# Four-layer transformer trunk with several attention kinds and squared-ReLU feed-forward

A Trainium2 kernel in Tile, and a series of changes to it. Each change is traced through the code, then its result is given.

The kernel records its work as tasks in `Plan`, each with an engine, a cost and the tasks it waits on. `Plan` orders the tasks of each engine before anything is issued. Weights arrive by DMA as `raw` tiles, are split on ACT and DVE into F32R high and low parts, and meet activations split the same way in PE products that accumulate in PSUM. Every `product` is chained behind the one before it through `main[0]`, and tokens such as `raw`, `w`, `wk`, `acc` and `q` stand in the plan for contested slots. In the last layer the first four feed-forward groups feed Strassen forms built by `Sums`, `down_out` moves the residual to token order in `res`, and the results are added there. Tile adds the semaphores and hands a slot to a tile at its first write.

## The inputs

The reference program's inputs, by name, type and shape:

~~~text
x: float32 [1, 256, 1024]
positions: int32 [1, 256]
attn_norm_g: float32 [4, 1024]
mlp_norm_g: float32 [4, 1024]
diff_w_in: float32 [2, 1024, 3072]
diff_w_out: float32 [2, 1024, 1024]
diff_lam_q1: float32 [2, 64]
diff_lam_k1: float32 [2, 64]
diff_lam_q2: float32 [2, 64]
diff_lam_k2: float32 [2, 64]
diff_subln_g: float32 [2, 128]
moba_w_in: float32 [1, 1024, 3072]
moba_w_out: float32 [1, 1024, 1024]
swa_w_in: float32 [1, 1024, 1280]
swa_b_in: float32 [1, 1280]
swa_sinks: float32 [1, 16]
swa_w_out: float32 [1, 1024, 1024]
mlp_w_up: float32 [4, 1024, 4096]
mlp_w_down: float32 [4, 4096, 1024]
final_norm_g: float32 [1024]
~~~

## The kernel

This version passes the check below. Parts that the changes do not touch are left out, as marked.

~~~python
import math
from contextlib import ExitStack
import numpy as np
import concourse.bass as bass
import concourse.tile as tile
from concourse import bass_isa, mybir
from concourse._compat import with_exitstack
from concourse.masks import make_identity
F32 = mybir.dt.float32
F32R = mybir.dt.float32r
I32 = mybir.dt.int32
AF = mybir.ActivationFunctionType
OP = mybir.AluOpType
AX = mybir.AxisListType
P = 128
D = 1024
S = 256
NT = S // P
DEPTH = 4
FF = 4096
HD = 64
EPS = 1e-6
THETA = 500000.0
NEG = -1.0e38
WARM = 8
RAW = 4
SPLIT = 3
TRIES = 8
SOON = 4.5
SHORT = 0.6
LESS = 2.0
WAY = 0.6
MARGIN = 56
OWN = 0.08
MOVE = (1.82, 1.95)
LATE = 4.0
ASIDE = ((0, 2), (0, 1, 2, 3, 4, 5), ())
EARLIER = {702: 0.7, 2508: 7.4, 2574: -1.3, 2675: -2.1, 4095: -0.9,
           4105: -5.225, 4107: -23.3, 4167: -3.1, 4176: 4, 4179: -7.9, 4180: 10.7, 4196: -23.9, 4270: 0.9, 4296: -7.5,
           4306: -5.2, 4309: -1.1, 4443: -7.1, 6439: -150, 6441: -150, 7311: 2.4}
def f(ap):
    return ap.bitcast(F32)
class Task:
    def __init__(self, engine, cost, do, after, lag, rank, take, order, name):
        self.lag, self.rank, self.order, self.name, self.ways = lag, rank, order, name, {engine: (cost, do)}
        self.after, self.take, self.gives, self.done = [x for x in after if x is not None], take or {}, [], 0.0
def after(x, engine):
    return x.lag if x.engine != engine else OWN if engine in ("DVE", "ACT") else 0.0
class Plan:
    def __init__(self, room):
        self.tasks, self.room, self.now, self.named = [], room, None, 0
    def add(self, engine, cost, do, after=(), lag=None, rank=1, take=None, named=True):
        lag = {"PE": 0.2, "POOL": 0.08}.get(engine, 0.13) if lag is None else lag
        t = Task(engine, cost, do, after, lag, rank, take, len(self.tasks), self.named if named else None)
        self.tasks.append(t)
        self.named += named
        return t
    def give(self, name, tasks, holder, i=0):
        back = [name, holder, i, len(tasks)]
        for t in tasks:
            t.gives.append(back)
    def forth(self, key):
        tokens = {k: [(0.0, x) for x in ids] for k, ids in self.room.items()}
        waits, ready, free, given = [len(t.after) for t in self.tasks], {}, {}, {}
        self.progress = 0.0
        def open_(t):
# ... lines 67 to 73 left out
        for _ in self.tasks:
# ... lines 75 to 112 left out
            for x in t.before:
                waits[x.order] -= 1
                if not waits[x.order]:
                    open_(x)
        return max(free.values())
    def back(self, last):
        waits, ready, free, held = [len(t.before) for t in self.tasks], {}, {}, [0.0] * len(self.tasks)
        for t in self.tasks:
            if not t.before:
                ready.setdefault(t.engine, []).append(t)
        for _ in self.tasks:
# ... lines 124 to 133 left out
            for x in t.after:
                held[x.order] = max(held[x.order], free[t.engine] + after(x, t.engine))
                waits[x.order] -= 1
                if not waits[x.order]:
                    ready.setdefault(x.engine, []).append(x)
    def first_key(self, t):
# ... lines 140 to 161 left out
class Ordered:
    def __init__(self, tc, engine):
        self.tc, self.engine = tc, engine
    def __getattr__(self, name):
# ... lines 166 to 170 left out
def trunk(ctx: ExitStack, tc: tile.TileContext, xT, gains, lams, swa_row, fng, weights, out):
    nc = tc.nc
    V, A, G, T = (Ordered(tc, x) for x in (nc.vector, nc.scalar, nc.gpsimd, nc.tensor))
    cst = ctx.enter_context(tc.tile_pool(name="cst", bufs=1))
    tiny = ctx.enter_context(tc.tile_pool(name="tiny", bufs=2))
    sb = ctx.enter_context(tc.tile_pool(name="sb", bufs=2))
    ps = ctx.enter_context(tc.tile_pool(name="ps", bufs=4, space=bass.MemoryType.PSUM))
    def bank(name, i=0):
        j = plan.now.got["wk"][i] if plan.now else 0
        return ps.tile([P, 512], F32, tag=f"wk{j}", name=name, bufs=1)
    def two_banks(name):
        return ps.tile([P, 2, 512], F32, tag="acc", name=name, bufs=2)
    def room(j, shape, name, dt=F32):
        return sb.tile(shape, dt, tag=f"slot{j}", name=name, bufs=1)
    def r3(n):
        return lambda t: t.rearrange("p (a b) -> p a b", a=n)
# ... lines 187 to 189 left out
    def act(n, do, after=(), more=0.0, **kw):
        return add("ACT", 0.105 + 0.00083 * n + more, do, after, **kw)
    def dve(n, do, after=(), more=0.0, **kw):
        return add("DVE", 0.072 + 0.00104 * n + more, do, after, **kw)
    PSUM, SCALED, SUMMED = -0.04, 0.09, 0.19
# ... lines 195 to 200 left out
    def on_dve(o, x, scale):
        V.tensor_scalar(o, x, scale, None, op0=OP.mult)
    def pe(cost, do, after=(), rank=1, **kw):
        return add("PE", cost, do, after, rank=rank, **kw)
    main = [None, 0.0]
    def product(cost, do, after, take=None, named=True):
        main[0] = t = pe(cost, do, [*after, main[0]], 2, take=take, named=named)
        main[1] += cost
        t.done = main[1]
        return t
# ... lines 211 to 214 left out
    def mm3(o, lh, ll, rh, rl, start, stop):
        matmul(o, lh, rh, start, False)
        matmul(o, lh, rl, False, False)
        matmul(o, ll, rh, False, stop)
    class Piece:
        def __init__(self, i, parts=1, loads=None, cuts=(0, 1024, 2048), split=True):
            self.i, self.hi, self.lo = i, [], []
            self.cuts, self.tiles = cuts, {}
            load = loads or []
            for h in range(len(load), parts):
                load.append(add("DMA", 3.2 / parts, lambda h=h: self.load(h, parts), load[-1:], lag=2.0,
                                take={"raw": 1} if h == 0 else None, named=h == 0))
            self.got = [load[(hi - 1) * parts // 2048] for hi in cuts[1:]]
            self.loaded = load[0]
            if split:
                self.split(self.got)
                give("raw", self.lo[-1:], load[0])
        def split(self, got):
            self.hi, self.lo = [], []
            for h, (lo, hi) in enumerate(zip(self.cuts, self.cuts[1:])):
                a = act(hi - lo, lambda h=h: self.high(h), [got[h], *self.hi[-1:]], take={"w": 1} if h == 0 else None, rank=3)
                b = dve(hi - lo, lambda h=h: self.low(h), [a], rank=3)
                self.hi.append(a)
                self.lo.append(b)
        def load(self, h, parts):
            if h == 0:
                j = plan.now.got["raw"][0]
                self.tiles["raw"] = sb.tile([P, 2048], F32, tag=f"raw{j}", name=f"raw{self.i}", bufs=1)
            s = slice(2048 * h // parts, 2048 * (h + 1) // parts)
            nc.sync.dma_start(self.tiles["raw"][:, s], weights[self.i, :, s])
        def high(self, h):
            if h == 0:
                j = plan.now.got["w"][0]
                for t in ("whi", "wlo"):
                    self.tiles[t] = sb.tile([P, 2048], F32R, tag=f"{t}{j}", name=f"{t}{self.i}", bufs=1)
            s = slice(*self.cuts[h:h + 2])
            A.activation(self.tiles["whi"][:, s], self.tiles["raw"][:, s], AF.Copy)
        def low(self, h):
            s = slice(*self.cuts[h:h + 2])
            V.tensor_tensor(self.tiles["wlo"][:, s], self.tiles["raw"][:, s], f(self.tiles["whi"][:, s]), op=OP.subtract)
        def at(self, w, n, k):
            return r3(n)(self.tiles[("whi", "wlo")[w]])[:, k]
        def ready(self, w, n, k):
            last = (k + 1) * 2048 // n
            return (self.hi, self.lo)[w][sum(c < last for c in self.cuts[1:])]
    class Form(Piece):
        def __init__(self, of, got, number):
            self.i, self.cuts, self.tiles, self.of = number, of.cuts, {}, of
            self.split(got)
        def high(self, h):
            self.tiles["raw"] = self.of.tiles["raw"]
            super().high(h)
# ... lines 267 to 272 left out
    def piece(**kw):
        pieces.append(Piece(len(pieces), **kw))
        return pieces[-1]
    def release(x):
        give("w", [main[0]], x.hi[0])
    hT = [cst.tile([P, 512], F32, name=f"hT{j}") for j in range(4)]
    xv = xT.rearrange("(b p) t -> p b t", p=P)
    gn = cst.tile([P, 2 * DEPTH * 8 + 2 + NT], F32, name="gn")
# ... lines 281 to 292 left out
    first_act = cst.tile([P, 1], F32, name="first_act")
# ... lines 294 to 296 left out
    ones = cst.tile([P, P], F32, name="ones")
    V.memset(ones, 1.0)
    minus_half = cst.tile([P, 2 * NT], F32, name="minus_half")
# ... lines 300 to 304 left out
    invt = cst.tile([P, NT, 8], F32, name="invt")
    for j in range(8):
        G.memset(invt[:, :, j:j + 1], float(inv[j]))
    ident = cst.tile([P, P], F32, name="ident")
    make_identity(nc, ident)
    causal = cst.tile([P, 3, P], F32, name="causal")
    band = cst.tile([P, 3, P], F32, name="band")
# ... lines 312 to 320 left out
    cc = cst.tile([P, NT, 16], F32, name="cc")
    sn = cst.tile([P, NT, 8], F32, name="sn")
    nsn = cst.tile([P, NT, 8], F32, name="nsn")
    nlam = cst.tile([P, 2 + MARGIN], F32, name="nlam")[:, :2]
    def rotary_tables():
# ... lines 326 to 330 left out
        posf = cst.tile([P, NT], F32, name="posf")
        small(lambda: G.tensor_copy(posf, posi))
        an = cst.tile([P, NT, 8], F32, name="an")
        lo = cst.tile([P, NT, 8], F32, name="an_lo")
        small(lambda: G.tensor_tensor(an, invt, posf[:, :, None].to_broadcast([P, NT, 8]), op=OP.mult))
        small(lambda: G.memset(lo, 0.0))
        q = cst.tile([P, NT, 8], F32, name="turns")
        part = cst.tile([P, NT, 8], F32, name="turns_part")
# ... lines 339 to 362 left out
        ab = cst.tile([P, NT, 8], F32, name="ab")
# ... lines 364 to 372 left out
    def lambdas(after):
        lam_init = [0.8 - 0.6 * math.exp(-0.3 * i) for i in (0, 3)]
        st = {}
        def load():
            st["lv"] = sb.tile([P, 4, 2, HD], F32, tag="y", name="lv")
            nc.sync.dma_start(st["lv"], bcast(lams, 8 * HD))
        def first():
            lp = st["lp"] = sb.tile([P, 2, 2, HD], F32, tag="ropea", name="lp", bufs=1)
            st["ls"] = cst.tile([P, 2, 2], F32, name="ls")
            V.tensor_tensor(lp, st["lv"][:, 0::2], st["lv"][:, 1::2], op=OP.mult)
            V.tensor_reduce(st["ls"], lp, axis=AX.X, op=OP.add)
        def last():
            V.tensor_tensor(nlam, st["ls"][:, 1], st["ls"][:, 0], op=OP.subtract)
            for s in range(2):
                V.tensor_scalar(nlam[:, s:s + 1], nlam[:, s:s + 1], -lam_init[s], None, op0=OP.add)
                V.tensor_scalar(sg[:, s:s + 1], sg[:, s:s + 1], 1.0 - lam_init[s], None, op0=OP.mult)
        a = add("DMA", 0.8, load, [after], lag=6.5)
        a = dve(512, first, [a], 0.2, rank=4)
        a = act(4, lambda: A.activation(st["ls"], st["ls"], AF.Exp), [a], 1.2, rank=4)
        return dve(0, last, [a], 0.4, rank=4)
    def rsqrt(y, x, n):
        t = tiny.tile([P, n], F32, tag="nw", name="nw", bufs=6)
        V.tensor_scalar(y.bitcast(I32), x.bitcast(I32), -0.5, 1597463007.0, op0=OP.mult, op1=OP.add)
        for _ in range(3):
            V.tensor_tensor(t, y, y, op=OP.mult)
            V.scalar_tensor_tensor(t, t, -0.5, x, op0=OP.mult, op1=OP.mult)
            V.scalar_tensor_tensor(y, t, 1.5, y, op0=OP.add, op1=OP.mult)
    norms = iter(range(100))
    class Normed:
        def __init__(self, gain):
            self.gain, self.both, self.acc = gain, [None] * 4, None
            self.x, self.r = (cst.tile([P, NT], F32, name=f"{x}{next(norms)}") for x in ("nx", "nr"))
            self.hi, self.lo, self.last = [None] * 8, [None] * 8, None
        def part(self, d, after, on_vector=False):
            j, b = d // 2, d % 2
            def high():
                if self.both[j] is None:
                    self.both[j] = sb.tile([P, 2, 2, S], F32R, tag=f"hg{j}", name=f"hg{j}", bufs=1)
                A.activation(self.both[j][:, b, 0], hT[j][:, S * b:S * b + S], AF.Copy, scale=self.gain[:, d:d + 1])
            def low():
                V.scalar_tensor_tensor(self.both[j][:, b, 1], hT[j][:, S * b:S * b + S], self.gain[:, d:d + 1],
                                       f(self.both[j][:, b, 0]), op0=OP.mult, op1=OP.subtract)
            def other_high():
                self.both[j] = sb.tile([P, 2, 2, S], F32R, tag=f"hg{j}", name=f"hg{j}", bufs=1)
# ... lines 417 to 422 left out
        def sum(self, j, after, rank=1):
            st = {}
            def square():
                if j == 0:
                    self.acc = sb.tile([P, 512], F32, tag="acc2", name="acc2", bufs=1)
                else:
                    st["sq"] = sb.tile([P, 512], F32, tag="sq", name="sq")
# ... lines 430 to 440 left out
        def row(self, rank=1):
            def do():
                self.s = sb.tile([P, S], F32, tag="rows", name="rows", bufs=1)
# ... lines 444 to 454 left out
        def column_by_products(self):
            x = self.x
            st = {}
            def do():
                st["p"] = bank("p_sum")
                for t in range(NT):
                    matmul(st["p"][:, P * t:P * t + P], self.acc[:, P * t:P * t + P], ones, True, True)
            def done():
                V.tensor_scalar(x, st["p"][:, :S].rearrange("p (t m) -> p t m", m=P)[:, :, 0], 1.0 / D, EPS,
                                op0=OP.mult, op1=OP.add)
            a = pe(0.45, do, [self.last], take={"wk": 1})
            z = dve(2, done, [a], 0.08)
            give("wk", [z], a)
            return x, z
        def factor(self, by_products):
            x, a = self.column_by_products() if by_products else self.column()
            if by_products:
                return add("POOL", 0.8, lambda: G.tensor_tensor(self.r, x, minus_half[:, :NT], op=OP.pow), [a])
            return dve(0, lambda: rsqrt(self.r, x, NT), [a], 1.8)
    PRODUCTS = ((0, 0), (1, 0), (0, 1))
    STEPS = (0.2267, 0.12)
    def proj(n, width):
        st, last = {}, []
        count = width // 256
        per = 8 // count
        for x in range(count):
            w = piece()
            last += projected(n, w, st, range(per * x, per * x + per), width)
            release(w)
        return (lambda t: st["p"][:, t, :width]), last[-NT:], last[0]
    def projected(n, w, st, ks, width=512, order=PRODUCTS):
        per, done = 2048 // width, []
        for at, (t, k, a, b) in enumerate((t, k, a, b) for k in ks for a, b in order for t in range(NT)):
            def do(t=t, k=k, a=a, b=b):
# ... lines 489 to 497 left out
        def load(y, h, parts, last):
            return add("DMA", 3.4 / parts, lambda: made[y].load(h, parts), last, lag=2.0, take={"raw": 1} if h == 0 else None)
# ... lines 500 to 524 left out
    def rope(x, nsub):
        ta = sb.tile([P, NT, nsub, 16], F32, tag="ropea", name="ropea", bufs=1)
        tb = sb.tile([P, NT, nsub, 16], F32, tag="ropeb", name="ropeb", bufs=1)
# ... lines 528 to 535 left out
    COLS = (slice(1, 1 + P), slice(1 + P, 1 + 3 * P))
    def scores(q, k, both, mask, sinks, sums_of, after, begin=None):
# ... lines 538 to 552 left out
        for c in range(2):
            for t, n in ((0, P), (1, S)):
                def least(c=c, t=t, n=n):
# ... lines 556 to 559 left out
                    if t == 0:
                        st["ns", c] = sb.tile([P, 7 * 64], F32, tag="ns", name="ns", bufs=2)
                        st["nm", c] = tiny.tile([P, NT], F32, tag="nm", name="nm", bufs=4)
# ... lines 563 to 590 left out
    class Keys:
        def __init__(self, both, after):
            self.tiles, self.both = [], both
            def clear():
                for x in range(2):
                    self.tiles.append(room(10 + x, [P, 2, 2, S], ("kpad", "kboth")[x], F32R))
                for t in self.tiles[:2 - both]:
                    for h, s in enumerate(HALVES):
                        G.memset(f(t[s, :, 1 - h, :]), 0.0)
            self.clear = add("POOL", 2.2 - 1.1 * both, clear, after)
    HALVES = [slice(HD * h, HD * h + HD) for h in range(2)]
# ... lines 602 to 614 left out
    class Queries:
        def __init__(self, both, src, after):
            p, a = turn(src, 2, after)
            def high():
                j = plan.now.got["q"][0]
                self.high = sb.tile([P, 2, S], F32R, tag=f"u{j - 2}", name="qh", bufs=1)
                self.both = room(j, [P, 2, 2, S], "qhl", F32R)
                A.activation(self.high, p(), AF.Copy, scale=0.125)
            def low():
                if not both:
                    V.scalar_tensor_tensor(self.both[:, 0], p(), 0.125, f(self.high), op0=OP.mult, op1=OP.subtract)
                    return
                for h, s in enumerate(HALVES):
                    V.scalar_tensor_tensor(self.both[s, :, h], p()[s], 0.125, f(self.high[s]), op0=OP.mult, op1=OP.subtract)
            def beside(copy):
                for h, s in enumerate(HALVES):
                    copy(self.both[HALVES[1 - h], :, h], f(self.high[s]))
            self.hi = act(512, high, [a], PSUM, take={"q": 1})
            lo = dve(1024 if both else 512, low, [self.hi], 0.29 * both)
            give("wk", [lo], a)
            self.ready = [lo, copied(512, beside, [self.hi])] if both else [lo]
            self.of = lambda b: lambda: (self.high[:, b], self.both[:, b] if both else self.both[:, 0, b])
    def put_keys(keys, src, n, after):
        p, a = turn(src, n, [keys.clear, *after])
        def high():
            for h, s in enumerate(HALVES):
                A.activation(keys.tiles[0][s, :n, h, :], p()[s], AF.Copy)
        def low():
            for h, s in enumerate(HALVES):
                o = keys.tiles[1][HALVES[1 - h] if keys.both else s, :n, h, :]
                V.tensor_tensor(o, p()[s], f(keys.tiles[0][s, :n, h, :]), op=OP.subtract)
# ... lines 646 to 652 left out
    class Diff:
        def __init__(self, slot):
            self.slot, self.parts, self.l0, self.et, self.ready, self.turn = slot, [None] * 8, {}, {}, {}, {}
        def head(self, h, q, k, after):
            g, l1 = h // 2, {}
            def begin():
                if g not in self.l0:
                    self.l0[g] = tiny.tile([P, 2, NT], F32, tag="l0", name="l0", bufs=3)
                l1[0] = tiny.tile([P, NT], F32, tag="l", name="l", bufs=6)
            st, exps, first = scores(q, k, True, causal, None, lambda c: l1[0] if c else self.l0[g][:, h % 2], after, begin)
            def combine():
                c2 = tiny.tile([P, NT], F32, tag="c2", name="c2")
# ... lines 665 to 681 left out
        def pair(self, g, v, after):
            st = {}
            def values():
                p = st["p"] = bank("p_av")
                for h in range(2):
                    et = self.et[2 * g + h]
                    o = [p[:, S * h + P * t:S * h + P * t + P] for t in range(NT)]
                    matmul(o[0], et[:, 0:P], v(2 * g + h, 0), True, True)
                    matmul(o[1], et[:, P:2 * P], v(2 * g + h, 0), True, False)
                    matmul(o[1], et[:, 2 * P:3 * P], v(2 * g + h, 1), False, True)
            def squares():
                ss = st["ss"] = tiny.tile([P, 2 * NT], F32, tag="ss", name="ss")
                for t in range(2 * NT):
                    junk = sb.tile([P, P], F32, tag="junk", name="junk", bufs=1)
                    A.activation(junk, st["p"][:, P * t:P * t + P], AF.Square, accum_out=ss[:, t:t + 1])
            def means():
                l0 = self.l0[g][:, :, :].rearrange("p a b -> p (a b)")
                el = tiny.tile([P, 2 * NT], F32, tag="el", name="el")
                V.scalar_tensor_tensor(el, l0, EPS, l0, op0=OP.mult, op1=OP.mult)
                V.scalar_tensor_tensor(st["ss"], st["ss"], 1.0 / P, el, op0=OP.mult, op1=OP.add)
            def power():
                st["y"] = tiny.tile([P, 2 * NT], F32, tag="ry", name="ry")
                G.tensor_tensor(st["y"], st["ss"], minus_half, op=OP.pow)
            def scaled():
                st["o"] = sb.tile([P, 2 * NT, P], F32, tag="o", name="o")
                V.tensor_tensor(st["o"], st["p"].rearrange("p (t m) -> p t m", m=P),
                                st["y"][:, :, None].to_broadcast([P, 2 * NT, P]), op=OP.mult)
            def turns():
                st["q"] = bank("p_o")
                for t in range(2 * NT):
                    transpose(st["q"][:, P * t:P * t + P], st["o"][:, t, :])
            gain = sg[:, self.slot:self.slot + 1]
            def high():
                st["both"] = room(14 + g, [P, 2, 2, S], "oo", F32R)
                A.activation(st["both"][:, :, 0], r3(2)(st["q"]), AF.Copy, scale=gain)
            def low():
                V.scalar_tensor_tensor(st["both"][:, :, 1], r3(2)(st["q"]), gain, f(st["both"][:, :, 0]),
                                       op0=OP.mult, op1=OP.subtract)
# ... lines 720 to 734 left out
    class Heads:
        def __init__(self, mask, sinks):
            self.parts, self.mask, self.sinks, self.et, self.ready, self.turn = [None] * 8, mask, sinks, {}, {}, {}
        def head(self, b, q, k, after):
            st2 = {}
            def begin():
                st2["l"] = tiny.tile([P, 2, NT], F32, tag="l", name="l", bufs=6)
            st, exps, first = scores(q, k, True, self.mask, self.sinks and self.sinks(b), lambda c: st2["l"][:, c], after, begin)
            ends, a = [], None
            for c in range(2):
                def inverse(c=c):
                    if c == 0:
                        st2["rl"] = tiny.tile([P, 2, NT], F32, tag="rl2", name="rl2", bufs=4)
# ... lines 748 to 765 left out
            return first
        def pair(self, g, v, shared, after):
            st = {}
            def values():
                p = st["p"] = bank("p_av")
                o = r3(2)(p)
                for m, cols in ((0, slice(0, S)), (1, slice(P, S))):
                    k = slice(S * m, S * m + S - P * m)
                    for b in (None,) if shared else range(2):
                        for c in range(2):
                            r, et = slice(HD * c, HD * c + HD), self.et[g, c]
                            if shared:
                                matmul(o[r, :, cols], v(m, c), et[:, :, k], m == 0, m == 1)
                            else:
                                matmul(o[r, b, cols], v(m, 2 * (2 * g + b) + c), et[:, b, k], m + b == 0, m == 1)
            def high():
                st["both"] = room(14 + g, [P, 2, 2, S], "oo", F32R)
                A.activation(st["both"][:, :, 0], r3(2)(st["p"]), AF.Copy)
            def low():
                V.tensor_tensor(st["both"][:, :, 1], r3(2)(st["p"]), f(st["both"][:, :, 0]), op=OP.subtract)
# ... lines 786 to 841 left out
    def windowed(n, r, keys):
        st = {}
        def load():
            st["bias"] = room(8, [P, 1024], "bias")
            st["rest"] = room(9, [P, 512], "rest")
            nc.sync.dma_start(st["bias"], bcast(swa_row, 1024))
            nc.sync.dma_start(st["rest"][:, :272], bcast(swa_row[1024:1296], 272))
# ... lines 849 to 851 left out
        class Sinks:
            def __init__(self, b):
                self.b = b
            def __getitem__(self, c):
# ... lines 856 to 858 left out
        for c, (width, other, pairs) in enumerate(((512, S, (0,)), (256, 0, (1,)), (512, 0, (2, 3)))):
            p, last, begin = proj(n, width)
            got, tile = [], [lambda: room(0, [P, NT, 512], "vkq"), lambda: sb.tile([P, NT, S], F32, tag="o", name="qn"),
# ... lines 862 to 889 left out
    def joined(o, p, after):
        st = {}
        def cross():
            st["c"] = r3(2)(sb.tile([P, 512], F32, tag="cross", name="cross"))
            A.activation(st["c"], p()[..., S:], AF.Copy)
        a = act(512, cross, after, PSUM, rank=-1)
        return dve(512, lambda: V.tensor_tensor(o(), p()[..., :S], st["c"], op=OP.add), [a], 0.1, rank=-1)
    def out_proj(parts, n):
        banks, adds, begins = {}, [], []
        for g in range(4):
# ... lines 900 to 903 left out
            for a, d in order:
                def do(a=a, d=d, w=w, g=g):
# ... lines 906 to 908 left out
                    mm3(banks[d // 4][:, d // 2 % 2, S * (d % 2):S * (d % 2) + S], w.at(0, 2, a)[:, c], w.at(1, 2, a)[:, c],
                        x(0), x(1), g + a + d % 2 == 0, g + a == 4)
                t = product(0.36, do, [*parts[2 * g + a][:2], w.ready(0, 2, a), w.ready(1, 2, a)],
                            {"acc": 1} if g + a == 0 and d % 4 == 0 else None)
                if g + a == 0 and d % 4 == 0:
                    begins.append(t)
                if g == 3 and a and d % 4 == 3:
                    for j in (d // 2 - 1, d // 2):
                        s = dve(512, lambda j=j: V.tensor_tensor(hT[j], banks[j // 2][:, j % 2], hT[j], op=OP.add), [t],
                                rank=3)
                        adds.append(s)
                        n.part(2 * j, [s])
                        n.part(2 * j + 1, [s])
                    give("acc", adds[-2:], begins[d // 4])
            release(w)
        return adds
    class Sums:
        def __init__(self, g, first, second, forms):
            self.ready, self.tiles = {}, {}
            (a, x), (b, y) = first, second
            tags = (("y", 2), ("y", 2), ("ropea", 1)) if g == 1 else (("o", 2), ("o", 2), ("ropeb", 1))
            def half(of, i):
                return r3(2)(of["u"])[:, :, P * i:P * i + P]
            def open_():
                both = room(g - 1, [P, 2, 2, 2, P], "uu", F32R)
                self.tiles.update({"a": both[:, 0], 1: both[:, 1]})
            def high_a():
                open_()
                A.activation(self.tiles["a"][:, 0], half(x, 0), AF.Copy)
            def low_a():
                V.tensor_tensor(self.tiles["a"][:, 1], half(x, 0), f(self.tiles["a"][:, 0]), op=OP.subtract)
            hi = act(256, high_a, [a], named=False)
            self.ready["a"] = dve(256, low_a, [hi], named=False)
            def raw(i):
                return self.raws[(i - 1) // 2][:, (i - 1) % 2]
            def sums():
                self.raws = [sb.tile([P, 2, 2, P], F32, tag="ns", name="sums", bufs=2) for _ in range(2)]
                for i, (tag, bufs) in enumerate(tags):
                    self.tiles[2 + i] = sb.tile([P, 2, 2, P], F32R, tag=tag, name="ss", bufs=bufs)
                V.tensor_tensor(raw(1), half(x, 1), half(y, 1), op=OP.add)
                V.tensor_tensor(raw(2), raw(1), half(x, 0), op=OP.subtract)
            def others():
                V.tensor_tensor(raw(3), half(x, 0), half(x, 1), op=OP.subtract)
                V.tensor_tensor(raw(4), half(y, 0), raw(2), op=OP.subtract)
            s = dve(512, sums, [a, b, hi, *(forms[-1].ready.values() if forms else [])], 0.15, named=False)
            s = dve(512, others, [s], 0.15, named=False)
            self.used = [s, self.ready["a"]]
            for i in range(1, 5):
                hi = act(256, lambda i=i: A.activation(self.tiles[i][:, 0], raw(i), AF.Copy), [s], named=False)
                self.ready[i] = dve(256, lambda i=i: V.tensor_tensor(
                    self.tiles[i][:, 1], raw(i), f(self.tiles[i][:, 0]), op=OP.subtract), [hi], named=False)
    def up_proj(n, then, forms=None):
        us, pair, read, done, used = [], {}, [None, None], [], {}
        for g in range(16):
            w = piece()
            st = {}
            turn = (0, 1) if g % 2 == 0 else (1, 0)
            order = [(b, part, k) for part in turn for b in range(2) for k in range(8)]
            if g == 0:
                order = [(b, part, 4 * q + k) for q in range(2) for part in turn for k in range(4) for b in range(2)]
            for at, (b, part, k) in enumerate(order):
                def do(b=b, part=part, k=k, w=w, st=st, turn=turn):
                    if not st:
                        st["p"] = two_banks("p_up")
                    block_step(st["p"][:, b], w.at(part, 8, k)[:, P * b:P * b + P], n.both[k // 2][:, k % 2], part,
                               k == 0 and part == turn[0], k == 7 and part == turn[1])
                held = [read[-2]] if forms is not None and at == 0 else []
                t = product(STEPS[part], do, [n.lo[k], w.ready(part, 8, k), *held], {"acc": 1} if at == 0 else None)
                begin = t if at == 0 else begin
            release(w)
            def sum_to(st=st):
                st["t"] = sb.tile([P, 512], F32, tag="relu", name="relu")
                return r3(2)(st["t"])
            a = joined(sum_to, lambda st=st: st["p"], [t, *(done[-2:-1] if forms is not None else [])])
            read.append(a)
            give("acc", [a], begin)
            def squared(st=st, g=g):
                st["u"] = sb.tile([P, 512], F32, tag=f"u{g % 2}", name="u", bufs=1)
                V.scalar_tensor_tensor(st["u"], st["t"], 0.0, st["t"], op0=OP.max, op1=OP.mult)
            def high(st=st, g=g):
                st["both"] = room(g, [P, 2, 2, S], "uu", F32R)
                A.activation(st["both"][:, :, 0], r3(2)(st["u"]), AF.Copy)
            def low(st=st):
                V.tensor_tensor(st["both"][:, :, 1], r3(2)(st["u"]), f(st["both"][:, :, 0]), op=OP.subtract)
            done.append(dve(512, squared, [a, *(used[g - 2] if forms is not None and g > 1 else [])]))
            a = done[-1]
            if forms is not None and g < 4:
                if g % 2:
                    forms.append(Sums(g, pair, (a, st), forms))
                pair = (a, st)
                if g % 2 == 0:
                    then(g)
                    us += [None, None]
                    continue
            a = act(512, high, [a])
            a = dve(512, low, [a])
            used[g] = [a]
            if forms and g in (1, 3):
                used[g] = used[g - 1] = [a, *forms[-1].used]
            us += [(a, lambda st=st, b=b: st["both"][:, b]) for b in range(2)]
            then(g)
        if forms is not None:
            forms.append(read)
        return us
    def down_proj(us, n, row):
        def into(j, p, last, begin):
            st = {}
            def to():
                st["y"] = sb.tile([P, 512], F32, tag="y", name="y")
                return r3(2)(st["y"])
            def scaled():
                V.tensor_tensor(r3(2)(st["y"]), r3(2)(st["y"]), row[0][:, None, :].to_broadcast([P, 2, S]), op=OP.mult)
                V.tensor_tensor(hT[j], st["y"], hT[j], op=OP.add)
            a = joined(to, p, [last])
            s = dve(1024, scaled, [a, row[1]], 0.2)
            n.part(2 * j, [s])
# ... lines 1025 to 1044 left out
    def stream_by_tokens():
        res, squares, last = [], [], None
        ends = main[0]
        def turns(x):
            if x == 0:
                res.extend(room(16 + t, [P, D], f"res{t}") for t in range(NT))
            squares.append(sb.tile([P, 2, 512], F32, tag=f"hg{2 + x}", name="squares", bufs=1))
            for j in range(2):
                V.transpose(squares[x][:, j], hT[2 * x + j])
        def moved(x, a):
            of = squares[x][32 * a:32 * a + 32].rearrange("p j (b t q k) -> p t q (j b) k", b=2, t=NT, q=4)
            for t in range(NT):
                for q in range(4):
                    to = res[t][32 * q:32 * q + 32, 512 * x:512 * x + 512].rearrange("p (c a k) -> p a c k", c=4, a=4)
                    A.activation(to[:, a], of[:, t, q], AF.Copy)
        for x in range(2):
            z = dve(1024, lambda x=x: turns(x), [ends, last], 0.1, named=False)
            for a in range(4):
                last = add("ACT", 1.7, lambda x=x, a=a: moved(x, a), [z, last], named=False)
        return res, last
    def down_out(us, factor, forms):
        st = {}
        res = stream_by_tokens()
        ss = cst.tile([P, NT, 4], F32, name="fss")
        x = cst.tile([P, NT], F32, name="fx")
        r = cst.tile([P, NT], F32, name="fr")
        last = []
        def load():
            last.extend(sb.tile([P, D], F32, tag=f"hg{t}", name=f"last{t}", bufs=1) for t in range(NT))
            st["grow"] = sb.tile([P, D], F32, tag="hg2", name="grow", bufs=1)
            nc.sync.dma_start(st["grow"], bcast(fng, D))
        loaded = add("DMA", 1.0, load, [factor[1], res[1]], lag=2.0)
        squares, gained, ends_of = {0: [], 1: []}, {0: [], 1: []}, {}
        def ended(t, p, lo, hi, part, after):
# ... lines 1079 to 1081 left out
            def square():
                sq = sb.tile([P, 512], F32, tag="sq", name="sq")
# ... lines 1084 to 1099 left out
        def send(t):
# ... lines 1101 to 1104 left out
            def rest():
                sq, y = sb.tile([P, 512], F32, tag="sq", name="sq"), res[0][t][:, D - S:]
# ... lines 1107 to 1154 left out
        def bank_of(x):
            if x not in sums:
                if x in (1, 5, 3, 8):
                    sums[x] = bank(f"p_{x}")
                else:
                    both = two_banks("p_last")
                    sums.update({y: both[:, j] for j, y in enumerate((6, 7) if x in (6, 7) else (2, 4))})
            return sums[x]
        def taken(x):
            if x in begin:
                return None
            for y in ((x,) if x in (1, 5, 3, 8) else (6, 7) if x in (6, 7) else (2, 4)):
                begin[y] = None
            return {"wk": 1} if x in (1, 5, 3, 8) else {"acc": 1}
# ... lines 1169 to 1172 left out
        def strassen(i):
            nonlocal z
            w = part[i]
            for k in range(4):
                g, b = k // 2, k % 2
                form, new = left[i], start(i)
                def do(k=k, g=g, b=b, form=form, new=new):
                    if isinstance(form, tuple):
                        u, s = us[4 * g + 2 + b][1](), slice(P * form[0], P * form[0] + P)
                        hi, lo = u[:, 0, s], u[:, 1, s]
                    else:
                        x = forms[g].tiles[form]
                        hi, lo = x[:, 0, b], x[:, 1, b]
                    mm3(bank_of(i), hi, lo, w.at(0, 4, k), w.at(1, 4, k), new, False)
                need = us[4 * g + 2 + b][0] if isinstance(form, tuple) else forms[g].ready[form]
                take = taken(i)
                z = product(0.68, do, [need, w.ready(1, 4, k), *(read[-1:] if i == 6 else [])], take, named=False)
                if take:
                    begin[i] = z
                at[i] = z
            release(w)
        def plain(w, c, q, last):
            nonlocal z
            ends = []
            steps = [(t, k, 0, 512) for k in range(4) for t in range(NT)]
            if c and last:
                steps = [(0, k, 0, 512) for k in range(4)] + [(1, k, x, x + S) for x in (0, S) for k in range(4)]
            for t, k, lo, hi in steps:
                apart, x = c and last and t, ((2, 4), (3, 8))[c][t]
                new = k == 0 if apart else start(x)
                def do(t=t, k=k, lo=lo, hi=hi, apart=apart, new=new, x=x):
                    if apart and lo + k == 0:
                        sums.update({(1, x): bank("p_end", x // S) for x in (0, S)})
                    u, s = us[4 * q + k][1](), slice(P * t, P * t + P)
                    mm3((sums[1, lo] if apart else bank_of(x))[:, lo:hi], u[:, 0, s], u[:, 1, s],
                        w.at(0, 4, k)[:, lo:hi], w.at(1, 4, k)[:, lo:hi], new, last and k == 3)
                take = {"wk": 2} if apart and lo + k == 0 else None if apart else taken(x)
                z = product(0.68 if hi - lo > S else 0.36, do, [us[4 * q + k][0], w.ready(1, 4, k), *(read[-2:-1] if take and x == 2 else [])],
                            take, named=lo == 0)
                if take and not apart:
                    begin[x] = z
                if last and k == 3:
                    ends.append((t, lo, hi, z))
            release(w)
            return ends
        def shared():
            x = {}
            def first():
                for y, tag in enumerate(("cross", "cross", "relu")):
                    x[y] = sb.tile([P, 512], F32, tag=tag, name="common")
                A.activation(x[0], sums[1], AF.Copy)
            def into(t, c, y):
                o = res[0][t][:, 512 * c:512 * c + 512]
                return lambda: V.scalar_tensor_tensor(o, x[y], factor[0][:, t:t + 1], o, op0=OP.mult, op1=OP.add)
            def add_to(y, p, z):
                return lambda: V.tensor_tensor(x[y], sums[p], x[z], op=OP.add)
            a = act(512, first, [at[1], res[1]], PSUM, named=False)
            give("wk", [a], begin[1])
            ready = [dve(512, lambda: into(0, 0, 0)(), [a, factor[1]], named=False)]
            a = dve(512, add_to(0, 6, 0), [*ready, at[6]], named=False)
            b = dve(512, add_to(1, 5, 0), [a, at[5]], named=False)
            ready.append(dve(512, lambda: into(0, 1, 1)(), [b], named=False))
            a = c = dve(512, add_to(0, 7, 0), [b, at[7]], named=False)
            ready.append(dve(512, lambda: into(1, 0, 0)(), [a], named=False))
            a = dve(512, add_to(2, 5, 0), [a], named=False)
            give("wk", [a], begin[5])
            ready.append(dve(512, lambda: into(1, 1, 2)(), [a], named=False))
            return ready
# ... lines 1241 to 1246 left out
        strassen(3)
        strassen(4)
        plain(early[2], 0, 4, False)
        strassen(2)
        ready = shared()
        plain(early[3], 0, 5, False)
        for c in range(2):
            for q in range(6 - 4 * c, 8):
                ends = plain(piece(), c, q, q == 7)
                if c and q == 6:
                    before_end = gathered(1, lambda: sums[8], z)
            for t, lo, hi, end in ends:
                ended(t, lambda t=t, lo=lo, hi=hi, c=c: sums[1, lo] if c and t else sums[((2, 4), (3, 8))[c][t]],
                      512 * c + lo, 512 * c + hi, c + (lo > 0),
                      [*ready, *([ends[-1][-1]] if c == 0 else [end, before_end] if t else [end])])
                if c and hi == 512:
                    send(t)
    made = {}
    row = cst.tile([P, S], F32, name="row")
    n = Normed(gv[:, 0, 0, :])
    for i in range(DEPTH):
# ... lines 1268 to 1273 left out
        def then(g):
            if g < 2:
                for j in (2 * g, 2 * g + 1):
                    n.sum(j, [adds[j]])
            if g == 2 and i + 1 < DEPTH:
                s = n.row()
                def do(n=n):
                    V.tensor_scalar(row, n.s, 1.0 / D, EPS, op0=OP.mult, op1=OP.add)
                    V.reciprocal(row, row)
                held["row"] = (row, dve(1700, do, [s], 0.15))
            elif g == 2:
                factor = cst.tile([P, NT], F32, name="factor")
                other = cst.tile([P, 1], F32, name="other")
                x, a = n.column()
                held["factor"] = (factor, dve(0, lambda: V.reciprocal(factor, x), [a]))
                add("POOL", 0.6, lambda: G.tensor_tensor(other, factor[:, :1], minus_half[:, :1], op=OP.pow),
                    [held["factor"][1]])
            elif g == 3 and i + 1 == DEPTH:
                plan.named += 8
        forms = [] if i + 1 == DEPTH else None
        us = up_proj(n, then, forms)
        if i + 1 < DEPTH:
            n = Normed(gv[:, 0, i + 1, :])
            down_proj(us, n, held["row"])
        else:
            down_out(us, held["factor"], forms)
    plan.run()
def by_pairs(a):
    return np.moveaxis(a.reshape(*a.shape[:-1], 2, 8, HD), -3, -2).reshape(a.shape)
def swa_columns(a):
    q, k, v = by_pairs(a[..., :1024]), a[..., 1024:1152], a[..., 1152:]
    return np.concatenate([v, k, q[..., :256]], axis=-1), q[..., 256:512], q[..., 512:]
def weight_pieces(arr):
    out = []
# ... lines 1308 to 1341 left out
def kernel(**inputs):
# ... lines 1343 to 1361 left out
    for name, a in given.items():
        a = np.ascontiguousarray(a)
        arrays[f"in_{name}"] = a
        args.append(nc.dram_tensor(f"in_{name}", a.shape, mybir.dt.from_np(a.dtype), kind="ExternalInput").ap())
    args.append(nc.dram_tensor("out", (S, D), F32, kind="ExternalOutput").ap())
# ... lines 1367 to 1371 left out
~~~

## The check

Each version is built for the chip and then run in the instruction-level simulator with its race detector on. The run must end, and the outputs must be finite and agree with the reference within bounds. A version can fail by a data race (a PSUM bank conflict among them), a semaphore race, a deadlock, NaN or inf, wrong values, a read of memory that it has not written, or a refusal by the build. The simulator fills memory that was never written with NaN and refuses most reads of bytes that still belong to an earlier tile. Tile gives a tile its slot at its first write; tiles of one tag take their slots in the order in which the code first writes them, while other ready work may be reordered; a deadlock over slots is found when the kernel is built.

## Change 1, to the kernel above

This one passes the check and is taken as given; some later changes start from it.

~~~diff
--- before.py
+++ after.py
@@ -238,8 +238,7 @@
                 self.lo.append(b)
         def load(self, h, parts):
             if h == 0:
-                j = plan.now.got["raw"][0]
-                self.tiles["raw"] = sb.tile([P, 2048], F32, tag=f"raw{j}", name=f"raw{self.i}", bufs=1)
+                self.tiles["raw"] = sb.tile([P, 2048], F32, tag="raw", name=f"raw{self.i}", bufs=RAW)
             s = slice(2048 * h // parts, 2048 * (h + 1) // parts)
             nc.sync.dma_start(self.tiles["raw"][:, s], weights[self.i, :, s])
         def high(self, h):
@@ -923,7 +922,7 @@
             release(w)
         return adds
     class Sums:
-        def __init__(self, g, first, second, forms):
+        def __init__(self, g, first, second):
             self.ready, self.tiles = {}, {}
             (a, x), (b, y) = first, second
             tags = (("y", 2), ("y", 2), ("ropea", 1)) if g == 1 else (("o", 2), ("o", 2), ("ropeb", 1))
@@ -940,17 +939,16 @@
             hi = act(256, high_a, [a], named=False)
             self.ready["a"] = dve(256, low_a, [hi], named=False)
             def raw(i):
-                return self.raws[(i - 1) // 2][:, (i - 1) % 2]
+                return f(self.tiles[i][:, 1])
             def sums():
-                self.raws = [sb.tile([P, 2, 2, P], F32, tag="ns", name="sums", bufs=2) for _ in range(2)]
                 for i, (tag, bufs) in enumerate(tags):
                     self.tiles[2 + i] = sb.tile([P, 2, 2, P], F32R, tag=tag, name="ss", bufs=bufs)
-                V.tensor_tensor(raw(1), half(x, 1), half(y, 1), op=OP.add)
-                V.tensor_tensor(raw(2), raw(1), half(x, 0), op=OP.subtract)
+                V.tensor_tensor(self.tiles[1][:, 1], half(x, 1), half(y, 1), op=OP.add)
+                V.tensor_tensor(self.tiles[2][:, 1], raw(1), half(x, 0), op=OP.subtract)
             def others():
-                V.tensor_tensor(raw(3), half(x, 0), half(x, 1), op=OP.subtract)
-                V.tensor_tensor(raw(4), half(y, 0), raw(2), op=OP.subtract)
-            s = dve(512, sums, [a, b, hi, *(forms[-1].ready.values() if forms else [])], 0.15, named=False)
+                V.tensor_tensor(self.tiles[3][:, 1], half(x, 0), half(x, 1), op=OP.subtract)
+                V.tensor_tensor(self.tiles[4][:, 1], half(y, 0), raw(2), op=OP.subtract)
+            s = dve(512, sums, [a, b, hi], 0.15, named=False)
             s = dve(512, others, [s], 0.15, named=False)
             self.used = [s, self.ready["a"]]
             for i in range(1, 5):
@@ -994,7 +992,7 @@
             a = done[-1]
             if forms is not None and g < 4:
                 if g % 2:
-                    forms.append(Sums(g, pair, (a, st), forms))
+                    forms.append(Sums(g, pair, (a, st)))
                 pair = (a, st)
                 if g % 2 == 0:
                     then(g)
~~~

## Change 2, on top of change 1

~~~diff
--- before.py
+++ after.py
@@ -238,7 +238,8 @@
                 self.lo.append(b)
         def load(self, h, parts):
             if h == 0:
-                self.tiles["raw"] = sb.tile([P, 2048], F32, tag="raw", name=f"raw{self.i}", bufs=RAW)
+                j = plan.now.got["raw"][0]
+                self.tiles["raw"] = sb.tile([P, 2048], F32, tag=f"raw{j}", name=f"raw{self.i}", bufs=1)
             s = slice(2048 * h // parts, 2048 * (h + 1) // parts)
             nc.sync.dma_start(self.tiles["raw"][:, s], weights[self.i, :, s])
         def high(self, h):
@@ -956,7 +957,7 @@
                 self.ready[i] = dve(256, lambda i=i: V.tensor_tensor(
                     self.tiles[i][:, 1], raw(i), f(self.tiles[i][:, 0]), op=OP.subtract), [hi], named=False)
     def up_proj(n, then, forms=None):
-        us, pair, read, done, used = [], {}, [None, None], [], {}
+        us, pair, read = [], {}, [None, None]
         for g in range(16):
             w = piece()
             st = {}
@@ -977,7 +978,7 @@
             def sum_to(st=st):
                 st["t"] = sb.tile([P, 512], F32, tag="relu", name="relu")
                 return r3(2)(st["t"])
-            a = joined(sum_to, lambda st=st: st["p"], [t, *(done[-2:-1] if forms is not None else [])])
+            a = joined(sum_to, lambda st=st: st["p"], [t])
             read.append(a)
             give("acc", [a], begin)
             def squared(st=st, g=g):
@@ -988,8 +989,7 @@
                 A.activation(st["both"][:, :, 0], r3(2)(st["u"]), AF.Copy)
             def low(st=st):
                 V.tensor_tensor(st["both"][:, :, 1], r3(2)(st["u"]), f(st["both"][:, :, 0]), op=OP.subtract)
-            done.append(dve(512, squared, [a, *(used[g - 2] if forms is not None and g > 1 else [])]))
-            a = done[-1]
+            a = dve(512, squared, [a, *(forms[-1].used if forms and g < 6 else [])])
             if forms is not None and g < 4:
                 if g % 2:
                     forms.append(Sums(g, pair, (a, st)))
@@ -1000,9 +1000,6 @@
                     continue
             a = act(512, high, [a])
             a = dve(512, low, [a])
-            used[g] = [a]
-            if forms and g in (1, 3):
-                used[g] = used[g - 1] = [a, *forms[-1].used]
             us += [(a, lambda st=st, b=b: st["both"][:, b]) for b in range(2)]
             then(g)
         if forms is not None:
@@ -1058,7 +1055,7 @@
         for x in range(2):
             z = dve(1024, lambda x=x: turns(x), [ends, last], 0.1, named=False)
             for a in range(4):
-                last = add("ACT", 1.7, lambda x=x, a=a: moved(x, a), [z, last], named=False)
+                last = add("ACT", 1.7, lambda x=x, a=a: moved(x, a), [z], named=False)
         return res, last
     def down_out(us, factor, forms):
         st = {}
~~~

`up_proj` replaces its `done` and `used` waits with `forms[-1].used` for `g < 6`, raw tiles return to `raw{j}` tags, and the `moved` tasks are no longer chained. Two things are to be checked: whether all reads of the `u{g % 2}` and `relu` tiles are planned before `squared` and `joined` rewrite their slots, and whether every `moved` write of `res` precedes its readers.

`u0` and `u1` have `bufs=1`, so `squared` of `g` = 3 claims the slot filled at `g` = 1. That older tile is read by the first `Sums` and, since odd `g` passes no `continue`, by `high` on ACT and `low` on DVE. `forms[-1].used` is `[s, self.ready["a"]]`, which covers only the `Sums` reads.

`low` of group 1 feeds only `us`, used after all sixteen groups. `squared` of group 3 leads to the next `Sums`, which gates `squared` of groups 4 and 5. With no edge between them, DVE carries `squared` of 3 ahead of `low` of 1. `squared` waits for the single `u1` slot, the slot waits for `low`, and `low` stands behind `squared`. Later adds queue there too, so both `acc` slots and the raw slots stay held.

`joined` also loses its wait for the two `relu` slots. Six of eight `moved` tasks lose every dependent, so `res` could be read early. That shows only in a run; the slot circle is met at build.

Verdict: it deadlocks.

Result: the version deadlocked.

~~~text
DeadlockException: Deadlock detected!
Tile raw164_9587 (needed by I-9588, InstDMACopy from kernel.py::244) is waiting for a slot of tag 'raw3' of pool 'sb' (bufs=1); all of that tag's slots are held by raw160_9365.
Tile raw165_9635 (needed by I-9636, InstDMACopy from kernel.py::244) is waiting for a slot of tag 'raw1' of pool 'sb' (bufs=1); all of that tag's slots are held by raw161_9415.
Tile raw166_9696 (needed by I-9697, InstDMACopy from kernel.py::244) is waiting for a slot of tag 'raw0' of pool 'sb' (bufs=1); all of that tag's slots are held by raw162_9477.
Tile u_9523 (needed by I-9524, InstTensorScalarPtr from kernel.py::167) is waiting for a slot of tag 'u1' of pool 'sb' (bufs=1); all of that tag's slots are held by u_9411.
[cut]
~~~

## Change 3, on top of change 1

~~~diff
--- before.py
+++ after.py
@@ -238,7 +238,8 @@
                 self.lo.append(b)
         def load(self, h, parts):
             if h == 0:
-                self.tiles["raw"] = sb.tile([P, 2048], F32, tag="raw", name=f"raw{self.i}", bufs=RAW)
+                j = plan.now.got["raw"][0]
+                self.tiles["raw"] = sb.tile([P, 2048], F32, tag=f"raw{j}", name=f"raw{self.i}", bufs=1)
             s = slice(2048 * h // parts, 2048 * (h + 1) // parts)
             nc.sync.dma_start(self.tiles["raw"][:, s], weights[self.i, :, s])
         def high(self, h):
@@ -1058,7 +1059,7 @@
         for x in range(2):
             z = dve(1024, lambda x=x: turns(x), [ends, last], 0.1, named=False)
             for a in range(4):
-                last = add("ACT", 1.7, lambda x=x, a=a: moved(x, a), [z, last], named=False)
+                last = add("ACT", 1.7, lambda x=x, a=a: moved(x, a), [z], named=False)
         return res, last
     def down_out(us, factor, forms):
         st = {}
@@ -1296,6 +1297,16 @@
         else:
             down_out(us, held["factor"], forms)
     plan.run()
+    ts=sorted([t for t in plan.tasks if t.engine=='PE'],key=lambda t:t.start)
+    e=0; tot=0
+    for t in ts:
+        g=t.start-e
+        if g>0.02:
+            tot+=g
+            why=max(t.after,key=lambda x:x.end+(x.lag if x.engine!='PE' else 0),default=None)
+            print('GAP %.2f at %.2f o%s why %s o%s'%(g,e,t.name,why and why.engine,why and why.name))
+        e=max(e,t.end)
+    print('GAPTOT %.2f pe end %.2f all %.2f'%(tot,e,max(t.end for t in plan.tasks)))
 def by_pairs(a):
     return np.moveaxis(a.reshape(*a.shape[:-1], 2, 8, HD), -3, -2).reshape(a.shape)
 def swa_columns(a):
~~~

Raw tiles return to `raw{j}` tags, each `moved` task waits on `z` alone instead of also on `last`, and a report of PE gaps is printed after `plan.run()`. Two things are to be checked: whether all `moved` writes of `res` are planned before `into` and `ended` use it, and whether all `moved` reads of `squares` precede the write of `grow` in `hg2`.

Eight `moved` tasks on ACT write `res`, four for each `x`. Each fills the 32-column strips of one `a`, so 512 columns are complete only after all four. `last` now names only `a` = 3, the second `z` waits on that one for `x` = 0, and `res[1]` is that one for `x` = 1. Six of the eight tasks have no dependent.

`back` starts from tasks whose `before` is empty, so no later task makes these six urgent, and they can sink behind other ACT work such as `first`. `first` waits on `[at[1], res[1]]`, and then `into` on DVE reads `res[0][0]` as its addend. Issued ahead of the missing `moved` writes, that read gets no wait on them. `res0` lives in `room(16 + t, ...)`, a slot that `oo` held as `room(14 + g, ...)` with `g` = 2. The unwritten strips are still bytes of `oo`.

`grow` claims the `hg2` slot only after the reads of `squares[0]`, so a late read delays it without being overwritten. The gap report adds no task. The read of `res0` is refused.

Verdict: it reads memory that it has not written, or goes out of bounds.

Result: the version read memory that it had not written, or went out of bounds.

~~~text
RuntimeError: Attempt to read data for sbuf tensor res0_10342 (id: 1383) accessed memory that's potentially conflicting with
  - oo_9068 (line 184, id: 1220)
~~~

## Change 4, on top of change 1

~~~diff
--- before.py
+++ after.py
@@ -238,7 +238,8 @@
                 self.lo.append(b)
         def load(self, h, parts):
             if h == 0:
-                self.tiles["raw"] = sb.tile([P, 2048], F32, tag="raw", name=f"raw{self.i}", bufs=RAW)
+                j = plan.now.got["raw"][0]
+                self.tiles["raw"] = sb.tile([P, 2048], F32, tag=f"raw{j}", name=f"raw{self.i}", bufs=1)
             s = slice(2048 * h // parts, 2048 * (h + 1) // parts)
             nc.sync.dma_start(self.tiles["raw"][:, s], weights[self.i, :, s])
         def high(self, h):
@@ -1184,7 +1185,7 @@
                     mm3(bank_of(i), hi, lo, w.at(0, 4, k), w.at(1, 4, k), new, False)
                 need = us[4 * g + 2 + b][0] if isinstance(form, tuple) else forms[g].ready[form]
                 take = taken(i)
-                z = product(0.68, do, [need, w.ready(1, 4, k), *(read[-1:] if i == 6 else [])], take, named=False)
+                z = product(0.68, do, [need, w.ready(1, 4, k), *(read[-2:-1] if i == 6 else [])], take, named=False)
                 if take:
                     begin[i] = z
                 at[i] = z
~~~

Raw tiles return to `raw{j}` tags, and `strassen(6)` waits on `read[-2:-1]` instead of `read[-1:]`. Two things are to be checked: whether the `acc` slot that `two_banks("p_last")` gives to `sums[6]` and `sums[7]` can be freed by its last `joined` read without a circular wait, and whether `got["raw"]` names a slot with no `high` or `low` reads outstanding.

`acc` has `bufs=2`. As `up_proj` ends, its slots hold `p_up` of groups 14 and 15, each read by the ACT copy and DVE add of `joined`. `read` is two `None` plus sixteen adds, so `read[-2:-1]` is group 14's. Group 15's copy waits on its own last product and on `squared` of group 13. `product` chains on `main[0]`, so these products all stand ahead of `strassen(6)`. The pair also draws `{"acc": 1}`, which comes back through `give("acc", [a], begin)` after an add. Readers such as `add_to(0, 6, 0)` wait on `at[6]`. The read that frees the slot needs nothing behind the waiting product.

`load` draws `{"raw": 1}`, and that id names the tag. `give("raw", self.lo[-1:], load[0])` returns it after the last `low`, which follows both `high` halves through `*self.hi[-1:]`. The first `low` has no edge to the last, but Tile keeps the slot until that read ends, so the DMA is held. A circle would need work that waits on the new load to stand ahead of that read on DVE. The new products are chained through `main[0]` behind products that wait on the older `low` halves through `w.ready`. The new `low` follows a `high` that draws `w`; with `SPLIT = 3` against `RAW = 4`, that token comes back through `release`, behind those same products.

Verdict: it passes the check.

Result: the version passed the check.

## Change 5, on top of change 4

~~~diff
--- before.py
+++ after.py
@@ -1185,7 +1185,7 @@
                     mm3(bank_of(i), hi, lo, w.at(0, 4, k), w.at(1, 4, k), new, False)
                 need = us[4 * g + 2 + b][0] if isinstance(form, tuple) else forms[g].ready[form]
                 take = taken(i)
-                z = product(0.68, do, [need, w.ready(1, 4, k), *(read[-2:-1] if i == 6 else [])], take, named=False)
+                z = product(0.68, do, [need, w.ready(1, 4, k), *(read[-1:] if i == 6 else [])], take, named=False)
                 if take:
                     begin[i] = z
                 at[i] = z
~~~

The wait of `strassen(6)` changes from `read[-2:-1]` to `read[-1:]`, the last `joined` task of `up_proj`. Two things are to be checked: whether the task in `read[-1:]` can finish without needing any product placed behind `strassen(6)`, and whether the `acc` tiles for `(6, 7)` and `(2, 4)` are first written in an order that matches the slots these waits guard.

`read` starts as `[None, None]` and gains one add per group, so `read[-1:]` is group 15's DVE add. That add waits on its ACT copy, which waits on group 15's last product and on `done[-2:-1]`, `squared` of group 13. `squared` of 13 rests on its own add and on `low` of group 11. `product` places each task it adds behind `main[0]`, so every product in this chain stands ahead of `strassen(6)`. Tasks that read its bank wait on `at[6]` and are planned later. The new wait ends.

`acc` has two slots, last held by groups 14 and 15. The pairs `(6, 7)` and `(2, 4)` each take one `two_banks("p_last")` tile. `strassen(6)` waits for group 15's add, and `plain` waits for group 14's through `read[-2:-1]` when it takes for `x == 2`. First writes follow the `main[0]` chain. The first pair finds the slot its own wait freed. The second, chained behind it, has both adds done. Each pair also draws `{"acc": 1}`, which the add of `joined` gives back, whichever product of the pair comes first. In either order a slot is free at each first write.

Verdict: it passes the check.

Result: the version passed the check.
